# A change to a kernel

A Trainium2 kernel in raw Bass. Each change is traced through the code before it is run; then its result is given, and at the end why.

## The inputs

From the reference program:

~~~python
D_MODEL = 1024
BATCH = 1
SEQ = 256
DEPTH = 2
DEC_BATCH = 8
DEC_SEQ = 8
PAST_LEN = 1024
PAGE_SIZE = 128
D_MIX = D_MODEL
D_A = D_MIX // 2
H_A = 4
DV_A = D_A // H_A
DQK_A = DV_A // 2
D_B = D_MIX - D_A
H_B = 4
DK_B = D_B // H_B
DV_B = D_B // H_B
CONV_W = 4
CHUNK = 64
Q_BLOCK = 128
D_FF = 2816
N_EXPERTS = 8
TOP_K = 2
D_FF_E = 2816
ALPHA = (2 * DEPTH) ** 0.25
BETA_INIT = (8 * DEPTH) ** -0.25
LN_EPS = 1e-5
N_DENSE = (DEPTH + 1) // 2
N_MOE = DEPTH // 2
A_Q = 2 * H_A * DQK_A
A_K = 2 * H_A * DQK_A
A_V = H_A * DV_A
B_QKV = 3 * D_B
B_BETA = H_B
B_DECAY = H_B
B_GATE = D_B
D_IN = A_Q + A_K + A_V + B_QKV + B_BETA + B_DECAY + B_GATE
SPLIT_IDX = (A_Q, A_Q + A_K, A_Q + A_K + A_V, A_Q + A_K + A_V + B_QKV,
             A_Q + A_K + A_V + B_QKV + B_BETA, A_Q + A_K + A_V + B_QKV + B_BETA + B_DECAY)
kernel_name = 'hymba_diffattn_gdn_deepnorm_adaln_step'
~~~

The reference program's inputs, by name, type and shape:

~~~text
x_prompt: float32 [1, 256, 1024]
x_sample: float32 [8, 8, 1024]
cache_k: float32 [2, 80, 128, 4, 128]
cache_v: float32 [2, 80, 128, 4, 128]
state_conv: float32 [2, 8, 3, 1536]
state_delta: float32 [2, 8, 4, 128, 128]
page_table: int32 [8, 8]
c_prompt: float32 [1, 1024]
c_sample: float32 [8, 1024]
w_in: float32 [2, 1024, 3592]
w_out: float32 [2, 1024, 1024]
lam_params: float32 [2, 4, 64]
subln_a: float32 [2, 128]
conv_w: float32 [2, 4, 1536]
a_log: float32 [2, 4]
dt_bias: float32 [2, 4]
norm_b: float32 [2, 128]
ada_w: float32 [2, 1024, 6144]
ada_b: float32 [2, 6144]
ln1_g: float32 [2, 1024]
ln1_b: float32 [2, 1024]
ln2_g: float32 [2, 1024]
ln2_b: float32 [2, 1024]
dense_w_up: float32 [1, 1024, 5632]
dense_w_down: float32 [1, 2816, 1024]
moe_router: float32 [1, 1024, 8]
moe_router_b: float32 [1, 8]
moe_w_up: float32 [1, 8, 1024, 5632]
moe_w_down: float32 [1, 8, 2816, 1024]
~~~

## The kernel

This version passes the check below. Parts that the changes do not touch are left out, as marked.

~~~python
from contextlib import ExitStack
import math
import numpy as np
import concourse.bass as bass
from concourse import mybir
ALU = mybir.AluOpType
ACT = mybir.ActivationFunctionType
AX = mybir.AxisListType
F32 = mybir.dt.float32
I32 = mybir.dt.int32
P = 128
D = 1024
KT = D // P
# ... lines 14 to 17 left out
NTOK = SEQ + NS
DEPTH = 2
H = 4
DQK = 64
PAST = 1024
# ... lines 23 to 31 left out
ALPHA = (2 * DEPTH) ** 0.25
LN_EPS = 1e-5
NEG = -1e30
LAM_INIT = [0.8 - 0.6 * math.exp(-0.3 * l) for l in range(DEPTH)]
SLOPE = [2.0 ** (-8.0 * (h + 1) / H) for h in range(H)]
LEVELS = [1, 2, 4, 8, 16, 32, 64]
# ... lines 38 to 54 stand in the diff
C_ROW = C_LOW + 64
C_IOTA = C_ROW + 3
C_GRP = C_IOTA + NTOK
C_PAIR = C_GRP + 9
C_KQ = C_PAIR + 64
C_QV = C_KQ + 64
NC = C_QV + 8
# ... lines 62 to 79 left out
def constant_tables():
# ... lines 81 to 104 left out
    for qt in range(2):
        q, k = qt * P + np.arange(P)[:, None], np.arange(SEQ)[None, :]
        dp[:, qt] = np.where(q >= k, k - q, NEG)
    ds = (np.arange(PAST)[None, :] - (PAST + rt[:, None])).astype(np.float32)
# ... lines 109 to 118 left out
        self.eng, self.sem, self.n, self.extra, self.start = eng, sem, 0, 0, 0
# ... lines 120 to 128 left out
def trunk_kernel(nc, x_p, x_s, cache_k, cache_v, st_conv, st_delta, ptab, c_p, c_s, w_in, w_out, lam_p,
# ... lines 130 to 132 left out
    with ExitStack() as ctx:
        def sb(name, shape, dt=F32):
            return ctx.enter_context(nc.sbuf_tensor(name, shape, dt))
        def sem(name):
            return ctx.enter_context(nc.semaphore(name))
        ps = ctx.enter_context(nc.psum_tensor("ps", [P, 8, 512], F32))
# ... lines 139 to 151 left out
        mod = sb("mod", [P, DEPTH, 48, 9])
# ... lines 153 to 158 left out
        va = piece(3 * 512).rearrange("p (a n) -> p a n", a=3)
        vrow = piece(4 * P).rearrange("p (a n) -> p a n", a=4)
# ... lines 161 to 165 left out
        kst = piece(3 * 512).rearrange("p (a n) -> p a n", a=3)
        vecT = sb("vecT", [P, 3, P])
        siluC = sb("siluC", [P, KT, 32])
        C = sb("C", [P, NC])
# ... lines 170 to 201 left out
        oA = cut(H * NTOK).rearrange("p (h t) -> p h t", h=H)
        ptr = ptb[:, 0:4, :].rearrange("p a n -> p (a n)").rearrange("p (a n) -> p a n", a=2)
# ... lines 204 to 208 left out
        Gb_e1, bbs1, QK1, XT1, qd1, kd1 = [g4() for _ in range(6)]
# ... lines 210 to 217 left out
        hrow = cut(3 * D).rearrange("p (a n) -> p a n", a=3)
        frow = cut(3 * D).rearrange("p (a n) -> p a n", a=3)
        XE = cut(KT * XN).rearrange("p (k t) -> p k t", k=KT)
        Sel, SelG = [cut(3 * XN).rearrange("p (a t) -> p a t", a=3) for _ in range(2)]
        GT = cut(3 * NTOK).rearrange("p (a t) -> p a t", a=3)
        silB = hT
        at[0] = 0
# ... lines 225 to 230 stand in the diff
            return t.rearrange("p (h t) -> p h t", h=H)[:, :, 0:a]
        s_tab = sem("tables_loaded")
        s_pt = sem("page_table_loaded")
        s_ones = sem("ones_written")
        s_full = [sem(f"chunk_loaded_{i}") for i in range(RING)]
        s_chunk = sem("chunk_done")
        s_vecT = sem("vectors_transposed")
        s_vec = sem("vectors_copied")
        s_xt = sem("x_transposed")
        s_silc = sem("silu_c")
# ... lines 241 to 247 stand in the diff
        s_sq = sem("ln_squared")
        s_var = sem("ln_var")
# ... lines 250 to 281 left out
        s_pO = sem("p_out")
# ... lines 283 to 372 left out
        block = ctx.enter_context(nc.Block())
        def full(pos, e=0):
# ... lines 375 to 380 stand in the diff
        def moe_slot(p, nk, W):
            return ring[:, (POS_MLP[1] + p) % RING, 0:nk * W].rearrange("p (k n) -> p k n", n=W)
        def moe_done(p, i):
            return s_chunk, POS_MLP[1] + p + 1 + i * PAIR_POS
# ... lines 385 to 394 left out
        def classes(eng, i):
            return [eng.value_load(cls[0:1, bass.ds(i + PAIRS * x, 1)], min_val=0, max_val=2) for x in range(2)]
        def wsrc(w, col):
            return w[:, bass.ds(col, CH)].rearrange("(k p) n -> p k n", p=P)
        N_TAB = [0]
        def tables(sp):
            def ld(dst, src):
                N_TAB[0] += 16
                sp.dma_start(dst, src).then_inc(s_tab, 16)
# ... lines 404 to 417 left out
            for l in range(DEPTH):
                ld(wba[:, l * KT:(l + 1) * KT, :], w_in[l][:, 3072:3080].rearrange("(k p) n -> p k n", p=P))
                ld(lamb[:, l, :], lam_p[l:l + 1].rearrange("o a b -> o (a b)").to_broadcast([P, 256]))
                ld(adt[:, 0, l, :], a_log[l:l + 1, :].to_broadcast([P, H]))
                ld(adt[:, 1, l, :], dt_bias[l:l + 1, :].to_broadcast([P, H]))
            ld(wr[:, 0:KT, :], m_r[0].rearrange("(k p) n -> p k n", p=P))
            ld(brb[:], m_rb[0:1, :].to_broadcast([P, NE]))
        N_TABLES = 16 * 26
        @block.sync
        def _(sp):
            tables(sp)
            assert N_TAB[0] == N_TABLES, N_TAB[0]
            sp.dma_start(pt_sb[:], ptab.rearrange("(o a) b -> o (a b)", o=1)).then_inc(s_pt, 16)
            def load(dst, src, pos, e=0, first=False):
# ... lines 432 to 444 stand in the diff
                        p = pos + 2 * j + part
                        load(chunk(p), wsrc(w_up, part * FF + CH * j), p, e)
                for d in range(4):
                    for n, (f0, nf) in enumerate(DN_ROWS):
                        p = pos + 2 * UP + 3 * d + n
                        load(chunk(p)[:, 0:nf, :],
                             w_dn[f0 * P:(f0 + nf) * P, CH * d:CH * (d + 1)].rearrange("(k p) n -> p k n", p=P), p, e)
                for p in range(pos + MLP_CH, pos + MLP_POS):
                    sp.wait_ge(s_chunk, p - RING + 1 + e * MLP_POS)
                    sp.sem_inc(full(p)[0], 16)
            for l in range(DEPTH):
                if l > 0:
                    sp.wait_ge(s_chunk, POS_VO[l - 1] + N_VO)
                sp.dma_start(rowb[0:24, :], st_conv[l].rearrange("s r n -> (s r) n")).then_inc(s_hist, 16)
                for c in range(N_WIN):
# ... lines 460 to 467 stand in the diff
                    sp.wait_ge(s_mB, 3 * l)
                    sp.wait_ge(s_out, 16 * 8 * l)
                def v_pages(s):
                    for p in range(NPG):
                        pg = sp.value_load(pt_sb[0:1, bass.ds(s * NPG + p, 1)], min_val=0, max_val=NPOOL - 1)
                        if l or not isinstance(s, int):
                            sp.wait_ge(s_vd, 64 * l + s * NPG + p - 7)
                        sp.dma_start(vring[:, p, :], cache_v[l, bass.ds(pg, 1)].rearrange("o k h d -> (o k) (h d)")
                                     ).then_inc(s_vf[p], 16)
                v_pages(0)
                with sp.Fori(1, NSEQ) as s:
# ... lines 479 to 481 left out
                else:
                    sp.wait_ge(s_route, 1)
                    with sp.Fori(0, PAIRS) as i:
# ... lines 485 to 487 left out
                        def slot(p, dst, src):
                            sp.wait_ge(s_chunk, POS_MLP[1] + p - RING + 1 + i * PAIR_POS)
                            sp.dma_start(dst, src.rearrange("(k p) n -> p k n", p=P)).then_inc(moe_full(p, i)[0], 16)
# ... lines 491 to 503 left out
        def _(pool):
            link = Chain(pool, s_cp)
            nc.gpsimd.memset(onesm[:], 1.0).then_inc(s_ones, 1)
            nc.gpsimd.memset(mean1[:], 1.0 / D).then_inc(s_ones, 1)
# ... lines 508 to 512 left out
            nc.gpsimd.memset(siluC[:], 0.0).then_inc(s_ones, 1)
            nc.gpsimd.memset(wba[:, DEPTH * KT:, :], 0.0).then_inc(s_ones, 1)
# ... lines 515 to 554 left out
        def _(pe):
            mm, tr = nc.tensor.matmul, nc.tensor.transpose
            def ln(n):
                for k in range(KT):
                    pe.wait_ge(s_lnin, KT * n + k + 1)
                    m = mm(ps[:, 0, 0:NTOK], mean1[:], xT[:, k, :], start=(k == 0), stop=(k == KT - 1))
                m.then_inc(s_mean, 1)
                for k in range(KT):
                    if k % 2 == 0:
                        pe.wait_ge(s_sq, 4 * n + k // 2 + 1)
                    m = mm(ps[:, 1, 0:NTOK], mean1[:], sq[:, k, :], start=(k == 0), stop=(k == KT - 1))
                m.then_inc(s_var, 1)
            def take(pos, e=0):
                pe.wait_ge(*full(pos, e))
                return chunk(pos)
# ... lines 570 to 589 left out
            def up(pos, e, nff, rhs, n):
                for j in range(UP):
# ... lines 592 to 595 left out
                    two_tiles(w, b, rhs, n).then_inc(s_chunk, 1)
                    w = take(pos + 2 * j + 1, e)
                    two_tiles(w, b + 2, rhs, n).then_inc(s_chunk, 1)
                pe.wait_ge(s_ff, nff + UP)
            def dense():
                up(POS_MLP[0], 0, 0, hT, NTOK)
                for d in range(4):
                    for i, (f0, nf) in enumerate(DN_ROWS):
# ... lines 604 to 608 left out
                        m.then_inc(s_chunk, 1 + (MLP_POS - MLP_CH if d == 3 and i == 2 else 0))
# ... lines 610 to 620 left out
            def big_slot(ci, j, i, h):
# ... lines 622 to 640 left out
                if len(halves) == 1:
                    m.then_inc(s_chunk, 1)
                elif h == 1:
                    m.then_inc(s_chunk, 2)
                elif q == 1:
                    m.then_inc(s_bh, 1)
            def small_slot(ci, cj, j, i):
# ... lines 648 to 672 left out
                if len(BIG[ci][0]) == 1:
                    m.then_inc(s_chunk, 1)
            def turn_small(cj, c, i):
                M, G = SMALL[cj]
                bank = 6 + c % 2
# ... lines 678 to 690 left out
            def down_big(ci, d, i):
# ... lines 692 to 699 left out
                m.then_inc(s_chunk, 1)
            def down_small(cj, d, i):
# ... lines 702 to 718 left out
                m.then_inc(s_chunk, 1)
# ... lines 720 to 769 left out
            for b, n in enumerate((100, 96, 64, 72)):
                m = tr(ps[:, 0, b * P:b * P + n], vrow[0:n, b, :], ident[0:n, 0:n])
            m.then_inc(s_vecT, 1)
            for k in range(KT):
                if k >= 4:
                    pe.wait_ge(s_lnin, k - 3)
                for t, (c0, nt) in enumerate(TILES):
# ... lines 777 to 809 stand in the diff
                    m = tr(ps[:, 7, 24 * f:24 * f + 24], rowb[0:24, f * P:(f + 1) * P], ident[0:24, 0:24])
                m.then_inc(s_histT, 1)
                for c in range(N_WIN):
                    w = take(POS_WIN[l] + c)
                    if c == 3:
                        pe.wait_ge(s_histc, l + 1)
                    if c >= 4:
                        pe.wait_ge(s_pev, N_WIN * l + c - 3)
                    two_tiles(w, 2 * (c % 4), hT).then_inc(s_chunk, 1)
                pe.wait_ge(s_pev, N_WIN * (l + 1))
                narrow(wba[:, l * KT:, :], 6)
                for c in range(2):
                    w = take(POS_VO[l] + c)
                    for t, (c0, nt) in enumerate(TILES):
                        for k in range(KT):
                            m = mm(ps[0:nt, 3 * c + t, 0:CH], hT[:, k, c0:c0 + nt], w[:, k, :],
                                   start=(k == 0), stop=(k == KT - 1))
                    m.then_inc(s_chunk, 1)
# ... lines 828 to 834 left out
                pe.wait_ge(s_pev, N_WIN * (l + 1))
# ... lines 836 to 849 left out
                units = [(h, qt) for h in range(H) for qt in range(2)]
                def scores(u):
                    h, qt = units[u]
                    nk = P * (qt + 1)
# ... lines 854 to 859 left out
                    for m_ in range(2):
                        r = slice(64 * m_, 64 * m_ + 64)
                        m = mm(ps[:, 2 * (u % 2) + m_, 0:nk], pA[r, h, qt * P:(qt + 1) * P],
                               pA[r, 4 + h, 0:nk], start=True, stop=True)
                    m.then_inc(s_pS, 1)
                scores(0)
# ... lines 866 to 871 stand in the diff
                    for kb in range(qt + 1):
# ... lines 873 to 885 stand in the diff
                    def turn(n):
                        pe.wait_ge(s_kf[n % 4], 16 * (4 * g + n // 4 + 1))
# ... lines 888 to 953 left out
                def prepare(T):
                    c0, nt = TILES[T]
# ... lines 956 to 1006 left out
                def outputs(T):
                    c0, nt = TILES[T]
# ... lines 1009 to 1073 left out
                levels((2,))
                pe.wait_ge(s_g2c, 17 * l + 17)
                outputs(2)
# ... lines 1077 to 1083 stand in the diff
                h_ready(2 * l + 1)
                if l == 0:
                    dense()
                else:
                    narrow(wr, 7)
                    narrow_rows(DEPTH, 6).then_inc(s_rt, 1)
                    for t, (c0, nt) in enumerate(TILES):
                        for k in range(KT):
                            m = tr(ps[0:nt, 2 * t + k // 4, (k % 4) * P:(k % 4 + 1) * P], hT[:, k, c0:c0 + nt], ident)
                    m.then_inc(s_hrT, 1)
                    pe.wait_ge(s_sel, 1)
                    for t, (c0, nt) in enumerate(TILES):
# ... lines 1096 to 1106 left out
                ln(4 * l + 3)
            pe.wait_ge(s_lnin, KT * 8 + KT)
            for t, (c0, nt) in enumerate(TILES):
                for k in range(KT):
                    m = tr(ps[0:nt, 2 * t + k // 4, (k % 4) * P:(k % 4 + 1) * P], xT[:, k, c0:c0 + nt], ident)
                m.then_inc(s_yT, 1)
        @block.scalar
        def _(act):
            A = nc.scalar.activation
            link = Chain(act, s_ca)
            def ln_stats(n):
                for p in range(4):
                    act.wait_ge(s_xc, 4 * n + p + 1)
                    A(sq[:, 2 * p:2 * p + 2, :], xc[:, 2 * p:2 * p + 2, :], ACT.Square).then_inc(s_sq, 1)
                act.wait_ge(s_var, n + 1)
# ... lines 1122 to 1128 stand in the diff
                      bias=mod[:, l, 24 * half + k, 0:1]).then_inc(s_h, 1)
            def ln_post(n, l, half):
                ln_stats(n)
                for k in range(KT):
                    act.wait_ge(s_xn, 4 * n + k // 2 + 1)
                    c = 32 * half + 8 * l + k
                    A(xT[:, k, :], xc[:, k, :], ACT.Identity, scale=vecT[:, 2, c:c + 1],
                      bias=vecT[:, 2, c + 16:c + 17]).then_inc(s_lnin, 1)
# ... lines 1137 to 1142 left out
            cps = ps[:, 0, 3 * P:3 * P + 72]
            A(vecT[:, 0, 0:100], ps[:, 0, 0:100], ACT.Copy).then_inc(s_vec, 1)
            A(vecT[:, 1, 0:96], ps[:, 0, P:P + 96], ACT.Copy).then_inc(s_vec, 1)
# ... lines 1146 to 1163 stand in the diff
                ln_mod(4 * l, l, 0)
                act.wait_ge(s_histT, l + 1)
                A(pBs[:, :, :, 0:3], ps[:, 7, 0:288].rearrange("p (f s r) -> p f s r", f=12, r=3), ACT.Copy).then_inc(s_histc, 1)
# ... lines 1167 to 1169 left out
                for c in range(N_WIN):
                    act.wait_ge(s_chunk, POS_WIN[l] + c + 1)
                    b = 2 * (c % 4)
                    if c < 4:
                        A(pA[:, 2 * c:2 * c + 2, :], ps[:, b:b + 2, 0:NTOK], ACT.Copy,
                          scale=DQK ** -0.5 if c < 2 else 1.0).then_inc(s_pev, 1)
                    elif c < 10:
                        f = 2 * (c - 4)
                        A(pB[:, f:f + 2, 3:3 + SEQ], ps[:, b:b + 2, 0:SEQ], ACT.Copy)
                        link(A(pBs[:, f:f + 2, :, 3:11], ps[:, b:b + 2, SEQ:NTOK].rearrange("p a (s r) -> p a s r", r=8), ACT.Copy))
# ... lines 1180 to 1206 left out
                for u in range(8):
                    h, qt = u // 2, u % 2
                    nk = P * (qt + 1)
                    act.wait_ge(s_pM, 8 * l + u + 1)
                    for m_ in range(2):
                        m = A(scb[:, u % 2, 512 * m_:512 * m_ + nk], scb[:, u % 2, 512 * m_:512 * m_ + nk], ACT.Exp,
                              bias=small[:, 100 + 4 * (u % 2) + m_:101 + 4 * (u % 2) + m_],
                              accum_out=small[:, 102 + 4 * (u % 2) + m_:103 + 4 * (u % 2) + m_])
# ... lines 1215 to 1226 stand in the diff
                        act.wait_ge(s_sS, NPAIR * l + i)
                    for a in range(2):
                        for m_ in range(2):
                            r = slice(64 * m_, 64 * m_ + 64)
                            m = A(qbd[r, a, :, 16 * a + 8 * m_:16 * a + 8 * m_ + 8],
                                  pA[r, 0:H, bass.ds(SEQ + a * DSEQ + i * (2 * DSEQ), DSEQ)], ACT.Copy)
                    m.then_inc(s_qb, 1)
                def pair_k(i, ns):
                    g = NPAIR * l + i
                    for n in ns:
                        act.wait_ge(s_kt, 16 * g + n + 1)
                        if not (l == 0 and isinstance(i, int) and i == 0 and n < 2):
                            act.wait_ge(s_kmm, 16 * g + n - 1)
                        A(ktb[:, n % 2, :], ps[:, n % 2, :], ACT.Copy).then_inc(s_ktA, 1)
# ... lines 1241 to 1243 left out
                def pair_out(i):
# ... lines 1245 to 1248 left out
                    A(ptb[:, 0:4, :], ps[:, 5, :].rearrange("p (a n) -> p a n", a=4), ACT.Copy).then_inc(s_sTc, 1)
                    for a in range(2):
                        act.wait_ge(s_sV, 2 * g + a + 1)
                        A(ob[:, a, :], ps[:, 7 - 2 * a, 0:P], ACT.Copy).then_inc(s_ob, 1)
                    act.wait_ge(s_oT, g + 1)
                    A(oA[:, :, bass.ds(SEQ + i * (2 * DSEQ), 2 * DSEQ)].rearrange("p h (a t) -> p h a t", a=2),
                      ps[:, 6, 0:64].rearrange("p (a h t) -> p h a t", a=2, h=H), ACT.Copy).then_inc(s_sO, 1)
# ... lines 1256 to 1270 left out
                for h in range(H + 1):
                    if h < H:
                        if h >= 2:
                            act.wait_ge(s_os, H * l + h - 1)
                        A(ctmp[:, h % 2, :], oA[:, h, :], ACT.Square).then_inc(s_oq, 1)
# ... lines 1276 to 1281 left out
                def prepare(T):
                    c0, nt = TILES[T]
# ... lines 1284 to 1296 left out
                def levels(tiles):
                    nt = TILES[tiles[0]][1]
                    for v in range(3 if tiles[0] == 2 else 7):
                        for x, T in enumerate(tiles):
                            i0 = 17 * l + (14 if T == 2 else 0) + len(tiles) * v + x
                            act.wait_ge(s_g1, i0 + 1)
                            A(c3(PREP[T][10], nt)[0:nt], c3(ps[0:nt, LEVEL_BANKS[T][0], :], nt), ACT.Copy).then_inc(s_g1c, 1)
                def outputs(T):
                    c0, nt = TILES[T]
                    n = 3 * l + T
                    smp = T == 2
                    if smp:
                        act.wait_ge(s_kqS, l + 1)
                        act.wait_ge(s_g2c, 17 * l + 17)
                        A(Rsb, ps[:, 1:3, :].rearrange("p b n -> p (b n)"), ACT.Copy).then_inc(s_kqc, 1)
# ... lines 1312 to 1316 left out
                    A(rr[0:nt, :], ps[0:nt, 2, :], ACT.Copy).then_inc(s_gr, 1)
                    act.wait_ge(s_gV, n + 1)
                    A(vn[0:nt, :], ps[0:nt, 3, :], ACT.Copy).then_inc(s_gv, 1)
# ... lines 1320 to 1340 left out
                def silu(pos, e, n0, n, first):
                    for j in range(UP):
                        act.wait_ge(s_chunk, pos + 2 * j + 1 + e * MLP_POS)
# ... lines 1344 to 1346 left out
                def pack(ci, cj, i):
                    N = places(ci, cj)[3]
                    for k in range(KT):
                        act.wait_ge(s_xeT, KT * i + k + 1)
                        A(XE[:, k, 0:N], ps[:, k, 0:N], ACT.Copy).then_inc(s_xe, 1)
# ... lines 1352 to 1375 left out
                def turn_small(cj, c, i):
                    M, G = SMALL[cj]
                    bank = 6 + c % 2
# ... lines 1379 to 1390 left out
                def gate_rows(ci, cj, i):
                    act.wait_ge(*moe_done(DN_POS + 22, i))
                    A(frow[:, 0, :].rearrange("p (b n) -> p b n", b=2), ps[:, 0:2, :], ACT.Copy).then_inc(s_fr, 1)
# ... lines 1394 to 1396 left out
                    for r, nr in enumerate(blocks):
                        act.wait_ge(s_gtT, 6 * i + per * (r + 1))
                        A(GT[0:nr, r, :], ps[0:nr, banks[r], 0:NTOK], ACT.Copy).then_inc(s_gt, per)
# ... lines 1400 to 1412 left out
                else:
                    act.wait_ge(s_out, 16 * 8 * DEPTH)
                    act.wait_ge(s_hrT, 1)
                    for t, (c0, nt) in enumerate(TILES):
                        A(hrow[0:nt, t, :].rearrange("p (a n) -> p a n", a=2), ps[0:nt, 2 * t:2 * t + 2, :], ACT.Copy).then_inc(s_hr, 1)
# ... lines 1418 to 1423 left out
            for t, (c0, nt) in enumerate(TILES):
                act.wait_ge(s_yT, t + 1)
                A(yrow[0:nt, t, :].rearrange("p (a n) -> p a n", a=2), ps[0:nt, 2 * t:2 * t + 2, :], ACT.Copy).then_inc(s_y, 1)
        @block.vector
        def _(dve):
            V = nc.vector
            link = Chain(dve, s_cd)
            def ln(n):
                dve.wait_ge(s_mean, n + 1)
                for p in range(4):
                    V.tensor_tensor(xc[:, 2 * p:2 * p + 2, :], xT[:, 2 * p:2 * p + 2, :],
                                    ps[:, 0:1, 0:NTOK].to_broadcast([P, 2, NTOK]), ALU.subtract).then_inc(s_xc, 1)
                dve.wait_ge(s_rstd, n + 1)
                for p in range(4):
                    V.tensor_tensor(xc[:, 2 * p:2 * p + 2, :], xc[:, 2 * p:2 * p + 2, :],
                                    rstd[:, 0:1, :].to_broadcast([P, 2, NTOK]), ALU.mult).then_inc(s_xn, 1)
            def seqs(t):
                return t.rearrange("p k (s r) -> p k s r", r=DSEQ)
            def per_seq(l, f0, nf):
# ... lines 1443 to 1455 stand in the diff
                t = seqs(ctmp[:, :, 0:NS])
                dve.wait_ge(s_lnin, KT * (4 * l + 2 * half + 1) + k0)
                link(V.tensor_tensor(t, seqs(src[:, :, SEQ:NTOK]), per_seq(l, g0, 2), ALU.mult))
                V.tensor_tensor(xT[:, k0:k0 + 2, SEQ:], xT[:, k0:k0 + 2, SEQ:], ctmp[:, :, 0:NS], ALU.add).then_inc(s_lnin, 2)
            for k in range(KT):
# ... lines 1461 to 1478 stand in the diff
                    m = V.tensor_reduce(lamw[:, a:a + 1], ctmp[:, 0, 0:64], AX.X, ALU.add)
                    if a == 0:
# ... lines 1481 to 1484 left out
                link(V.tensor_scalar(lamc[:, l, 0:1], lamw[:, 4:5], -LAM_INIT[l], None, ALU.add))
                link(V.scalar_tensor_tensor(out=lamc[:, l, 1:2], in0=C[:, C_ROW + 2:C_ROW + 3], scalar=lamc[:, l, 0:1],
# ... lines 1487 to 1493 stand in the diff
                for f in range(12):
                    dve.wait_ge(s_pev, N_WIN * l + 5 + f // 2)
# ... lines 1496 to 1500 left out
                    wc = lambda i: vecT[:, 1, 48 * l + 12 * i + f:48 * l + 12 * i + f + 1]
                    V.tensor_scalar(out_p, pB[:, f, 0:SEQ], wc(0), None, ALU.mult)
                    link(V.tensor_scalar(out_s, smp[:, :, 0:DSEQ], wc(0), None, ALU.mult))
                    for i in range(1, CW):
                        m = V.scalar_tensor_tensor(out=out_p, in0=pB[:, f, i:i + SEQ], scalar=wc(i), in1=out_p, op0=ALU.mult, op1=ALU.add)
                        m = V.scalar_tensor_tensor(out=out_s, in0=smp[:, :, i:i + DSEQ], scalar=wc(i), in1=out_s, op0=ALU.mult, op1=ALU.add)
# ... lines 1507 to 1522 left out
                for c in range(2):
                    dve.wait_ge(s_chunk, POS_VO[l] + c + 1)
# ... lines 1525 to 1533 left out
                V.tensor_copy(kst[0:NS, 2, :], ps[0:NS, 2, :]).then_inc(s_kst, 1)
# ... lines 1535 to 1547 left out
                def p_max(uu):
                    h, qt = uu // 2, uu % 2
                    nk = P * (qt + 1)
                    dve.wait_ge(s_pS, 8 * l + uu + 1)
                    if uu >= 2:
                        dve.wait_ge(s_pT, 8 * l + uu - 1)
                    for m_ in range(2):
                        m = V.scalar_tensor_tensor(out=scb[:, uu % 2, 512 * m_:512 * m_ + nk], in0=dP[:, qt, 0:nk], scalar=SLOPE[h],
                                                   in1=ps[:, 2 * (uu % 2) + m_, 0:nk], op0=ALU.mult, op1=ALU.add)
                    link(m)
                    V.tensor_reduce(small[:, 100 + 4 * (uu % 2):102 + 4 * (uu % 2)],
                                    scb[:, uu % 2, 0:1024].rearrange("p (a n) -> p a n", a=2)[:, :, 0:nk],
                                    AX.X, ALU.max, negate=True).then_inc(s_pM, 1)
                def p_probs(uu):
                    nk = P * (uu % 2 + 1)
                    b = 102 + 4 * (uu % 2)
                    dve.wait_ge(s_pE, 8 * l + uu + 1)
                    link(V.reciprocal(small[:, b:b + 2], small[:, b:b + 2]))
                    link(V.tensor_scalar(small[:, b + 1:b + 2], small[:, b + 1:b + 2], lamc[:, l, 0:1], None, ALU.mult))
                    p1, p2 = scb[:, uu % 2, 0:nk], scb[:, uu % 2, 512:512 + nk]
                    link(V.tensor_scalar(p1, p1, small[:, b:b + 1], None, ALU.mult))
                    V.scalar_tensor_tensor(out=p1, in0=p2, scalar=small[:, b + 1:b + 2], in1=p1, op0=ALU.mult, op1=ALU.add).then_inc(s_pA, 1)
                p_max(0)
# ... lines 1571 to 1577 stand in the diff
                    if l or not (isinstance(i, int) and i == 0):
                        dve.wait_ge(s_sT, g)
                    V.scalar_tensor_tensor(out=scb[:, 0, 0:PAST], in0=dS[:], scalar=C[:, C_ROW:C_ROW + 1],
                                           in1=ps[:, 2:4, :].rearrange("p a n -> p (a n)"), op0=ALU.mult, op1=ALU.add)
                    link(V.scalar_tensor_tensor(out=scb[:, 0, PAST:PAST + NS], in0=dN[:, bass.ds(i, 1), :].rearrange("p o n -> p (o n)"),
                                                scalar=C[:, C_ROW:C_ROW + 1], in1=ps[:, 4, 0:NS], op0=ALU.mult, op1=ALU.add))
# ... lines 1584 to 1588 left out
                    if l or not (isinstance(i, int) and i == 0):
# ... lines 1590 to 1611 left out
                def prepare(T):
                    c0, nt = TILES[T]
# ... lines 1614 to 1650 left out
                def right_side(T):
                    c0, nt = TILES[T]
# ... lines 1653 to 1670 left out
                def sample_states():
# ... lines 1672 to 1684 left out
                    V.tensor_tensor(c3(oG, nt), c3(ps[:, 4, :], nt), c3(qd, nt), ALU.add).then_inc(s_goa, 1)
# ... lines 1686 to 1693 left out
                def mix(T):
                    c0, nt = TILES[T]
# ... lines 1696 to 1698 left out
                    V.scalar_tensor_tensor(out=mixT[:, 4:8, c0:c0 + nt], in0=c3(oG, nt), scalar=vecT[:, 0, 98 + l:99 + l],
                                           in1=pA[:, 8:12, c0:c0 + nt], op0=ALU.mult, op1=ALU.mult).then_inc(s_mB, 1)
# ... lines 1701 to 1716 left out
                    m = V.tensor_copy(kqp[:, h, 0:NSEQ, 8:16], c3(qd, NS)[:, h, :].rearrange("p (s t) -> p s t", t=DSEQ))
                m.then_inc(s_kq, 1)
                right_side(2)
# ... lines 1720 to 1726 stand in the diff
                ln(4 * l + 1)
                ln_mod(4 * l + 2, l, 1)
                dve.wait_ge(s_xa, 2 * l + 2)
                def swiglu(pos, e, n0, n, js):
                    for j in js:
                        dve.wait_ge(s_sil, n0 + j + 1)
                        dve.wait_ge(s_chunk, pos + 2 * j + 2 + e * MLP_POS)
                        b = 4 * (j % 2) + 2
                        V.tensor_tensor(ff[:, 2 * j:2 * j + 2, 0:n], sil[:, j % 2, :, 0:n], ps[:, b:b + 2, 0:n], ALU.mult).then_inc(s_ff, 1)
                def select(ci, cj, eb, es, table, what):
                    so, N = places(ci, cj)[2:4]
                    for t in range(3):
                        for e, c0, c1 in ((eb, 0, so), (es, so, N)):
                            col = lambda w: route[:, w, t, bass.ds(e, 1)]
                            m = V.tensor_scalar(table[:, t, c0:c1], C[:, C_IOTA:C_IOTA + c1 - c0], col(2), col(what), ALU.is_equal, ALU.mult)
# ... lines 1742 to 1795 left out
                def pair(i, final=False):
# ... lines 1797 to 1801 left out
                    for k in range(KT):
                        dve.wait_ge(s_cb, KT * i + k + 1)
                        dve.wait_ge(s_fa, KT * (i + 1))
                        V.tensor_tensor(mixT[:, k, :], mixT[:, k, :], ps[:, k, 0:NTOK], ALU.add).then_inc(s_fa, 1)
                if l == 0:
                    swiglu(POS_MLP[0], 0, 0, NTOK, range(UP))
                    for d in range(4):
                        dve.wait_ge(s_chunk, POS_MLP[0] + 2 * UP + 3 * d + 3)
                        residual(ps[:, 2 * d:2 * d + 2, :], 2 * d, l, 1)
                else:
                    dve.wait_ge(s_nar, DEPTH + 1)
# ... lines 1813 to 1859 left out
                    V.tensor_scalar(order[:], small[:, 16:24], -1.0, None, ALU.add).then_inc(s_route, 1)
# ... lines 1861 to 1866 left out
                    V.tensor_tensor(cls[:], small[:, 32:40], small[:, 40:48], ALU.add).then_inc(s_route, 1)
                    dve.wait_ge(s_out, 16 * 8 * DEPTH)
# ... lines 1869 to 1903 left out
~~~

## The check

Each version is built for the chip and then run in the instruction-level simulator with its race detector on. The run must end, and the outputs must be finite and agree with the reference within bounds. A version can fail by a data race, a semaphore race, a deadlock, NaN or inf, wrong values, a read of memory that it has not written, or a refusal by the build. The simulator fills memory that was never written with NaN and refuses most reads of bytes that still belong to an earlier tile.

## Change 1, to the kernel above

~~~diff
--- before.py
+++ after.py
@@ -38,17 +38,20 @@
 TILES = [(0, 128), (128, 128), (256, 64)]
 RING = 6
 CH = 256
-ADA_CH = 6 * D // CH
+ADA_EARLY = 2 * D // CH
+ADA_LATE = 4 * D // CH
 WIN_COLS = [0, 256, 512, 768] + [1536 + 256 * j for j in range(6)] + [3080, 3336]
 N_WIN = len(WIN_COLS)
-N_VO = 6
+N_VO = 6 + ADA_LATE
 UP = FF // CH
 DN_ROWS = [(0, 8), (8, 8), (16, 6)]
 MLP_CH = 2 * UP + 4 * len(DN_ROWS)
 MLP_POS = 36
-POS_WIN = [2 * ADA_CH, 2 * ADA_CH + N_WIN + N_VO + MLP_POS]
+POS_WIN = [2 * ADA_EARLY, 2 * ADA_EARLY + N_WIN + N_VO + MLP_POS]
 POS_VO = [p + N_WIN for p in POS_WIN]
 POS_MLP = [p + N_VO for p in POS_VO]
+POS_ADA = [p + 2 for p in POS_VO]
+POS_WO = [p + 2 + ADA_LATE for p in POS_VO]
 C_ID, C_TRI, C_TRIS, C_SAME, C_LEV = 0, 128, 256, 320, 384
 C_SEQM = C_LEV + 7 * 128
 C_LOW = C_SEQM + 8
@@ -225,6 +228,7 @@
         ffS = piece(FT * P).rearrange("p (f t) -> p f t", f=FT)
         silS, ffr = [piece(512) for _ in range(2)]
         sil = kst[:, :, :].rearrange("p a n -> p (a n)")[:, 0:4 * NTOK].rearrange("p (b a t) -> p b a t", b=2, a=2)
+        mrow = vrow.rearrange("p a n -> p (a n)").rearrange("p (a n) -> p a n", a=2)
         ident = C[:, C_ID:C_ID + P]
         tri = C[:, C_TRI:C_TRI + P]
         def c3(t, a):
@@ -241,7 +245,6 @@
         s_adE = sem("mod_rows")
         s_adT = sem("mod_turned")
         s_modev = sem("mod_copied")
-        s_mod = sem("mod_ready")
         s_lnin = sem("ln_input")
         s_mean = sem("ln_mean")
         s_xc = sem("ln_centered")
@@ -375,6 +378,15 @@
             return s_full[pos % RING], 16 * (pos // RING + 1) + e * (16 * MLP_POS // RING)
         def chunk(pos):
             return ring[:, pos % RING, :].rearrange("p (k n) -> p k n", n=CH)
+        def ada_chunk(n):
+            if n < 2 * ADA_EARLY:
+                return n // ADA_EARLY, n % ADA_EARLY, n
+            l, c = divmod(n - 2 * ADA_EARLY, ADA_LATE)
+            return l, ADA_EARLY + c, POS_ADA[l] + c
+        def mods(l, half=0, gate=False):
+            if half == 0 and not gate:
+                return s_modev, ADA_EARLY * (l + 1)
+            return s_modev, 2 * ADA_EARLY + ADA_LATE * l + (4 if half == 0 else 16 if gate else 12)
         def moe_full(p, i):
             n = POS_MLP[1] + p
             return s_full[n % RING], 16 * (n // RING + 1) + i * (16 * PAIR_POS // RING)
@@ -432,13 +444,9 @@
                 if not first:
                     sp.wait_ge(s_chunk, pos - RING + 1 + e * MLP_POS)
                 sp.dma_start(dst, src).then_inc(full(pos)[0], 16)
-            for c in range(RING):
-                load(chunk(c), wsrc(ada_w[0], CH * c), c, first=True)
-            for l in range(DEPTH):
-                with sp.Fori(1 if l == 0 else 0, ADA_CH // RING) as i:
-                    for c in range(RING):
-                        sp.wait_ge(s_chunk, ADA_CH * l + c - RING + 1 + i * RING)
-                        sp.dma_start(chunk(c), wsrc(ada_w[l], i * (RING * CH) + CH * c)).then_inc(s_full[c], 16)
+            for n in range(2 * ADA_EARLY):
+                l, c, pos = ada_chunk(n)
+                load(chunk(pos), wsrc(ada_w[l], CH * c), pos, first=n < RING)
             def mlp(w_up, w_dn, pos, e=0):
                 for j in range(UP):
                     for part in range(2):
@@ -460,8 +468,11 @@
                     load(chunk(POS_WIN[l] + c), wsrc(w_in[l], WIN_COLS[c]), POS_WIN[l] + c)
                 for c in range(2):
                     load(chunk(POS_VO[l] + c), wsrc(w_in[l], 1024 + CH * c), POS_VO[l] + c)
+                for c in range(ADA_EARLY, ADA_EARLY + ADA_LATE):
+                    p = POS_ADA[l] + c - ADA_EARLY
+                    load(chunk(p), wsrc(ada_w[l], CH * c), p)
                 for c in range(4):
-                    load(chunk(POS_VO[l] + 2 + c), wsrc(w_out[l], CH * c), POS_VO[l] + 2 + c)
+                    load(chunk(POS_WO[l] + c), wsrc(w_out[l], CH * c), POS_WO[l] + c)
                 if l == 0:
                     sp.wait_ge(s_pt, 16)
                 else:
@@ -777,33 +788,33 @@
                     m = tr(ps[:, 1 + k % 4, c0:c0 + nt], xrow[0:nt, t, k * P:(k + 1) * P], ident[0:nt, 0:nt])
                 m.then_inc(s_xt, 1)
             pe.wait_ge(s_silc, 1)
-            def turn_mod(c, n):
+            def ada_rows(n, bank, c0, copied):
+                w = take(ada_chunk(n)[2])
+                if copied:
+                    pe.wait_ge(s_adE, copied)
+                for k in range(KT):
+                    g = 32 * (k % 4)
+                    m = mm(ps[g:g + 32, bank, c0:c0 + CH], siluC[:, k, :], w[:, k, :], start=(k < 4), stop=(k >= 4))
+                m.then_inc(s_chunk, 1)
+            def ada_turn(n, bank, c0, free):
                 pe.wait_ge(s_adE, n + 1)
-                if not (isinstance(n, int) and n < 2):
-                    pe.wait_ge(s_modev, n - 1)
+                if free:
+                    pe.wait_ge(s_modev, free)
                 for o in range(2):
-                    m = mm(ps[:, 5 * (c % 2), 16 * o:16 * o + 9], kst[:, c % 2, o * P:(o + 1) * P], C[:, C_GRP:C_GRP + 9],
+                    m = mm(ps[:, bank, c0 + 16 * o:c0 + 16 * o + 9], mrow[:, n % 2, o * P:(o + 1) * P], C[:, C_GRP:C_GRP + 9],
                            start=True, stop=True)
                 m.then_inc(s_adT, 1)
-            def ada(i):
-                for c in range(RING):
-                    n = i * RING + c
-                    pe.wait_ge(s_full[c], 16 + 16 * i)
-                    if c >= 2 or not isinstance(i, int):
-                        pe.wait_ge(s_adE, n - 1)
-                    for k in range(KT):
-                        g = 32 * (k % 4)
-                        m = mm(ps[g:g + 32, 6 + c % 2, 0:CH], siluC[:, k, :], chunk(c)[:, k, :], start=(k < 4), stop=(k >= 4))
-                    m.then_inc(s_chunk, 1)
-                    if c >= 1 or not isinstance(i, int):
-                        turn_mod((c - 1) % RING, n - 1)
-            ada(0)
-            with pe.Fori(1, DEPTH * ADA_CH // RING) as i:
-                ada(i)
-            turn_mod(RING - 1, DEPTH * ADA_CH - 1)
-            pe.wait_ge(s_modev, DEPTH * ADA_CH)
+            for n in range(2 * ADA_EARLY):
+                ada_rows(n, 6 + n % 2, 0, max(n - 1, 0))
+                if n >= 1:
+                    ada_turn(n - 1, 5, 0, n - 1)
+                if n == 4:
+                    ln(0)
+            ada_turn(2 * ADA_EARLY - 1, 5, 0, 2 * ADA_EARLY - 1)
+            pe.wait_ge(s_modev, 2 * ADA_EARLY)
             for l in range(DEPTH):
-                ln(4 * l)
+                if l > 0:
+                    ln(4 * l)
                 h_ready(2 * l)
                 pe.wait_ge(s_hist, 16 * (l + 1))
                 for f in range(12):
@@ -866,6 +877,9 @@
                 for u, (h, qt) in enumerate(units):
                     if u + 1 < 8:
                         scores(u + 1)
+                    n = 2 * ADA_EARLY + ADA_LATE * l + 2 * u
+                    ada_rows(n, 6, 0, n)
+                    ada_rows(n + 1, 6, CH, 0)
                     pe.wait_ge(s_pA, 8 * l + u + 1)
                     if u >= 1:
                         pe.wait_ge(s_pTc, 8 * l + u)
@@ -873,13 +887,16 @@
                         m = tr(ps[:, 4, kb * P:(kb + 1) * P], scb[:, u % 2, kb * P:(kb + 1) * P], ident)
                     m.then_inc(s_pT, 1)
                     pe.wait_ge(s_pTc, 8 * l + u + 1)
-                    if u >= 2:
-                        pe.wait_ge(s_pO, 8 * l + u - 1)
+                    if u >= 1:
+                        pe.wait_ge(s_pO, 8 * l + u)
                     for kb in range(qt + 1):
-                        m = mm(ps[:, 5 + u % 2, 0:P], va[:, kb, h * P:(h + 1) * P], ptr[:, u % 2, kb * P:(kb + 1) * P],
+                        m = mm(ps[:, 5, 0:P], va[:, kb, h * P:(h + 1) * P], ptr[:, u % 2, kb * P:(kb + 1) * P],
                                start=(kb == 0), stop=(kb == qt))
                     m.then_inc(s_pV, 1)
+                    ada_turn(n, 7, 0, n)
+                    ada_turn(n + 1, 7, 32, 0)
                 pe.wait_ge(s_pO, 8 * (l + 1))
+                pe.wait_ge(s_modev, 2 * ADA_EARLY + ADA_LATE * (l + 1))
                 def pair_scores(i):
                     g = NPAIR * l + i
                     early = l == 0 and isinstance(i, int) and i == 0
@@ -1077,7 +1094,7 @@
                 pe.wait_ge(s_mB, 3 * (l + 1))
                 pe.wait_ge(s_mA, H * (l + 1))
                 for c in range(4):
-                    w = take(POS_VO[l] + 2 + c)
+                    w = take(POS_WO[l] + c)
                     two_tiles(w, 2 * c, mixT).then_inc(s_chunk, 1)
                 ln(4 * l + 1)
                 ln(4 * l + 2)
@@ -1122,7 +1139,9 @@
                 link(A(lnv[:], ps[:, 1, 0:NTOK], ACT.Ln, bias=cols[:, 0:1]))
                 A(rstd[:, 0, :], lnv[:], ACT.Exp, scale=-0.5).then_inc(s_rstd, 1)
             def ln_mod(n, l, half):
-                ln_stats(n)
+                if n > 0:
+                    ln_stats(n)
+                act.wait_ge(*mods(l, half))
                 for k in range(KT):
                     act.wait_ge(s_xn, 4 * n + k // 2 + 1)
                     A(hT[:, k, 0:SEQ], xc[:, k, 0:SEQ], ACT.Identity, scale=mod[:, l, 24 * half + 8 + k, 0:1],
@@ -1146,18 +1165,16 @@
             A(vecT[:, 2, 0:64], ps[:, 0, 2 * P:2 * P + 64], ACT.Copy).then_inc(s_vec, 1)
             link(A(siluC[:, :, 0:1], cps[:, 0:8].rearrange("p (k o) -> p k o", o=1), ACT.Silu))
             A(siluC[:, :, 1:9], cps[:, 8:72].rearrange("p (s k) -> p k s", k=8), ACT.Silu).then_inc(s_silc, 1)
-            def mod_rows(i):
-                for c in range(RING):
-                    n = i * RING + c
-                    act.wait_ge(s_chunk, n + 1)
-                    if c >= 2 or not isinstance(i, int):
-                        act.wait_ge(s_adT, n - 1)
-                    A(kst[:, c % 2, 0:CH], ps[:, 6 + c % 2, 0:CH], ACT.Copy).then_inc(s_adE, 1)
-            mod_rows(0)
-            with act.Fori(1, DEPTH * ADA_CH // RING) as i:
-                mod_rows(i)
+            def mod_rows(n, bank, c0):
+                act.wait_ge(s_chunk, ada_chunk(n)[2] + (2 if c0 == 0 and bank == 6 and n >= 2 * ADA_EARLY else 1))
+                if n >= 2:
+                    act.wait_ge(s_adT, n - 1)
+                A(mrow[:, n % 2, :], ps[:, bank, c0:c0 + CH], ACT.Copy).then_inc(s_adE, 1)
+            for n in range(2 * ADA_EARLY):
+                mod_rows(n, 6 + n % 2, 0)
+                if n == 4:
+                    ln_stats(0)
             for l in range(DEPTH):
-                act.wait_ge(s_mod, 2 * (l + 1))
                 act.wait_ge(s_vec, 3)
                 act.wait_ge(s_lam, 3 * l + 1)
                 A(lamw[:, 2:4], lamw[:, 0:2], ACT.Exp).then_inc(s_lam, 1)
@@ -1215,12 +1232,15 @@
                         if m_ == 0:
                             link(m)
                     m.then_inc(s_pE, 1)
+                    n = 2 * ADA_EARLY + ADA_LATE * l + 2 * u
+                    mod_rows(n, 6, 0)
+                    mod_rows(n + 1, 6, CH)
                     act.wait_ge(s_pT, 8 * l + u + 1)
                     if u >= 2:
                         act.wait_ge(s_pV, 8 * l + u - 1)
                     A(ptr[:, u % 2, 0:nk], ps[:, 4, 0:nk], ACT.Copy).then_inc(s_pTc, 1)
                     act.wait_ge(s_pV, 8 * l + u + 1)
-                    A(oA[:, h, qt * P:(qt + 1) * P], ps[:, 5 + u % 2, 0:P], ACT.Copy).then_inc(s_pO, 1)
+                    A(oA[:, h, qt * P:(qt + 1) * P], ps[:, 5, 0:P], ACT.Copy).then_inc(s_pO, 1)
                 act.wait_ge(s_qbz, l + 1)
                 def pair_q(i):
                     if l or not (isinstance(i, int) and i == 0):
@@ -1443,13 +1463,17 @@
                 m = mod[:, l, f0:f0 + nf, 1:9].rearrange("p k (s o) -> p k s o", o=1)
                 return m.to_broadcast([P, nf, NSEQ, DSEQ])
             def ln_mod(n, l, half):
-                ln(n)
+                if n > 0:
+                    ln(n)
+                dve.wait_ge(*mods(l, half))
                 dve.wait_ge(s_xn, 4 * (n + 1))
                 link(V.tensor_tensor(seqs(hT[:, :, SEQ:]), seqs(xc[:, :, SEQ:]), per_seq(l, 24 * half + 8, 8), ALU.mult))
                 V.tensor_tensor(seqs(hT[:, :, SEQ:]), seqs(hT[:, :, SEQ:]), per_seq(l, 24 * half, 8), ALU.add).then_inc(s_hs, 1)
                 V.tensor_scalar(xT[:], xT[:], ALPHA, None, ALU.mult).then_inc(s_xa, 1)
             def residual(src, k0, l, half):
                 g0 = 24 * half + 16 + k0
+                if k0 == 0:
+                    dve.wait_ge(*mods(l, half, True))
                 for o in range(2):
                     V.scalar_tensor_tensor(out=xT[:, k0 + o, 0:SEQ], in0=src[:, o, 0:SEQ], scalar=mod[:, l, g0 + o, 0:1],
                                            in1=xT[:, k0 + o, 0:SEQ], op0=ALU.mult, op1=ALU.add)
@@ -1461,18 +1485,18 @@
                 dve.wait_ge(s_xt, k + 1)
                 V.tensor_copy(xT[:, k, :], ps[:, 1 + k % 4, 0:NTOK]).then_inc(s_lnin, 1)
             dve.wait_ge(s_vec, 3)
-            for l in range(DEPTH):
-                with dve.Fori(0, ADA_CH // RING) as i:
-                    for c in range(RING):
-                        dve.wait_ge(s_adT, ADA_CH * l + c + 1 + i * RING)
-                        b = vecT[:, 0, bass.ds(48 * l + 2 * c + i * (2 * RING), 2)].rearrange("p (a o) -> p a o", o=1)
-                        V.tensor_tensor(mod[:, l, bass.ds(2 * c + i * (2 * RING), 2), :],
-                                        ps[:, 5 * (c % 2), 0:32].rearrange("p (a n) -> p a n", a=2)[:, :, 0:9],
-                                        b.to_broadcast([P, 2, 9]), ALU.add).then_inc(s_modev, 1)
-                dve.wait_ge(s_modev, ADA_CH * (l + 1))
-                for half in range(2):
-                    f = 24 * half + 8
-                    V.tensor_scalar(mod[:, l, f:f + 8, :], mod[:, l, f:f + 8, :], 1.0, None, ALU.add).then_inc(s_mod, 1)
+            def mod_add(n, bank, c0):
+                l, c, _ = ada_chunk(n)
+                dve.wait_ge(s_adT, n + 1)
+                V.scalar_tensor_tensor(out=mod[:, l, 2 * c:2 * c + 2, :],
+                                       in0=ps[:, bank, c0:c0 + 32].rearrange("p (a n) -> p a n", a=2)[:, :, 0:9],
+                                       scalar=1.0 if c // 4 in (1, 4) else 0.0,
+                                       in1=vecT[:, 0, 48 * l + 2 * c:48 * l + 2 * c + 2].rearrange("p (a o) -> p a o", o=1).to_broadcast([P, 2, 9]),
+                                       op0=ALU.add, op1=ALU.add).then_inc(s_modev, 1)
+            for n in range(2 * ADA_EARLY):
+                if n == 4:
+                    ln(0)
+                mod_add(n, 5, 0)
             for l in range(DEPTH):
                 for a in range(2):
                     link(V.tensor_tensor(ctmp[:, 0, 0:64], lamb[:, l, 128 * a:128 * a + 64], lamb[:, l, 128 * a + 64:128 * a + 128], ALU.mult))
@@ -1487,7 +1511,6 @@
                                             in1=C[:, C_ROW + 1:C_ROW + 2], op0=ALU.mult, op1=ALU.add))
                 V.tensor_scalar(lamw[:, 5:6], vecT[:, 0, 96 + l:97 + l], 1.0 - LAM_INIT[l], None, ALU.mult).then_inc(s_lam, 1)
                 dve.wait_ge(s_lam, 3 * l + 3)
-                dve.wait_ge(s_mod, 2 * (l + 1))
                 ln_mod(4 * l, l, 0)
                 dve.wait_ge(s_histc, l + 1)
                 link(V.memset(pB[:, :, 0:3], 0.0))
@@ -1571,7 +1594,13 @@
                 for uu in range(8):
                     if uu + 1 < 8:
                         p_max(uu + 1)
+                    n = 2 * ADA_EARLY + ADA_LATE * l + 2 * uu
+                    if uu > 0:
+                        mod_add(n - 2, 7, 0)
+                        mod_add(n - 1, 7, 32)
                     p_probs(uu)
+                mod_add(n, 7, 0)
+                mod_add(n + 1, 7, 32)
                 def pair(i):
                     g = NPAIR * l + i
                     dve.wait_ge(s_sS, g + 1)
@@ -1720,7 +1749,7 @@
                 sample_states()
                 mix(2)
                 for c in range(4):
-                    dve.wait_ge(s_chunk, POS_VO[l] + 2 + c + 1)
+                    dve.wait_ge(s_chunk, POS_WO[l] + c + 1)
                     if c == 0:
                         dve.wait_ge(s_xa, 2 * l + 1)
                     residual(ps[:, 2 * c:2 * c + 2, :], 2 * c, l, 0)
~~~

### Trace

1. Hunks in order.
- Constants: `CH=256`, `ADA_EARLY=8`, `ADA_LATE=16`, `N_WIN=12`, `N_VO=22`. `POS_WIN=[16,86]`, `POS_VO=[28,98]`, `POS_ADA=[30,100]`, `POS_WO=[46,116]`, `POS_MLP=[50,120]`.
- `mrow`: new view of `vrow`, shape [P,2,256].
- `s_mod` removed.
- `ada_chunk`, `mods`: map n to (layer, column chunk, ring position) and to an `s_modev` count.
- SP: 16 early loads; 16 late loads per layer between the V columns and `w_out`.
- PE: `ada_rows`, `ada_turn`; early rows in banks 6/7, turns in bank 5, `ln(0)` at n=4.
- PE prompt loop: late rows in bank 6, turns in bank 7, PV always in bank 5; wait on `s_modev` after it.
- PE and DVE: `w_out` positions become `POS_WO`.
- ACT: `ln_mod` waits on `mods`; `mod_rows` writes `mrow`; `ln_stats(0)` at n=4; late copies in the loop.
- DVE: `ln_mod` and `residual` wait on `mods`; `mod_add` folds in the +1.0; late adds in the loop.

2. Ring counts. The old `POS_MLP[1]` was 48+12+6+36+18=120 and the new one is 120, so `moe_slot` and `moe_full` keep their phase. `POS_MLP[0]=50` is no multiple of 6, but `chunk(pos)` and `full(pos)` both go by `pos % RING`, so slot and count agree. Position 30: slot 0, count 96, loaded after `s_chunk>=25`. PE increments `s_chunk` in position order: 28, 29, then 30..45 in the prompt loop, then 46..49.

3. SP order against PE. The loads of 46..49 wait for `s_chunk>=41..44`, the last two reached at u=6 of the prompt loop (positions 42, 43). `v_pages` follows in SP order and feeds only the sample attention after that loop. The Pool queue's lines 515 to 554 are left out. No cycle appears in the printed lines.

4. `mrow` against `vrow`. PE transposes `vrow` first, then increments `s_vecT`. ACT writes `mrow` only after `s_chunk>=1`, posted by a later matmul. The Trainium skill, "PSUM — Partial Sum Buffer", states that matmuls start and complete in program order, so the reads of `vrow` are over. Later users of `vrow` are not among the printed lines. Reuse of slot `n % 2`: `act.wait_ge(s_adT, n - 1)` means turn n-2 has read it. Every byte of `mrow[:, n%2, :]` is written by the copy before `ada_turn` passes `s_adE>=n+1`.

5. Early phase banks. Rows n go to bank 6+n%2 after `s_adE>=n-1`: the copy of n-2 from that bank is finished. Turn n-1 writes bank 5 after `s_modev>=n-1`, that is after `mod_add(n-2)`. Is bank 0 free for `ln(0)` at n=4? ACT's `cps` reads and `vecT` copies sit in bank 0, but ACT's copies behind them have posted `s_adE>=4` before turn 3, and `s_silc` was awaited. Bank 1 held x transposes k=0 and 4; `s_lnin` reaches 8 before the mean finishes, and the variance matmuls follow.

6. Deadlock at n=4? PE: rows 4, turn 3 (needs `s_adE>=4`, `s_modev>=3`), `ln(0)`. DVE: `mod_add(0..3)` needs `s_adT>=4`, given by turn 3; then `ln(0)` waits for `s_mean`. ACT: `mod_rows(4)` needs `s_chunk>=5`, `s_adT>=3`; then `ln_stats(0)` gets `s_xc`, posts `s_sq`, receives `s_var`, posts `s_rstd`. DVE finishes `ln(0)` and waits for `s_adT>=5`, which turn 4 posts after rows 5. The chain runs through.

7. Values of `mod`. Chunk c fills features 2c, 2c+1. The scale features 8..15 and 32..39 are c=4..7 and 16..19, matching `c // 4 in (1, 4)`. `mods(0)=8`, `mods(1)=16`. For l=0 the first gate (c=8..11) needs 16+4=20; half 1 shift and scale (c=12..19) need 28; the last gate needs 32. For l=1: 36, 44, 48. `mod_add` has one PSUM tensor input and one SBUF input, which is legal. The DVE's own wait on `s_modev` covers its read after write.

8. Late rows in bank 6. `ada_rows(n, 6, 0, n)` waits `s_adE>=n`, so both earlier copies are done. `ada_rows(n+1, 6, CH, 0)` writes columns 256..511. The "PSUM" page warns that a `first_mm` clears the bits of the whole bank on its quadrants. Group n is complete (k=0..7) before group n+1 starts, and data is kept, so nothing is lost. ACT's copy of n waits `s_chunk >= pos+2`: for n=16, 32, after both groups. That line keeps ACT off bank 6 while PE writes it.

9. Is bank 6 free at the first late write, n=16? `narrow(wba[:, l * KT:, :], 6)` is called with a 6 earlier in the layer. Its readers and the waits in lines 828 to 849 and 854 to 859 are largely left out. The printed lines show that the earlier version wrote bank 6 first at u=1, after `s_pA>=2`, while the new write precedes even `s_pA>=1`. What is awaited before `scores(0)` cannot be established, so this stays unproven either way.

10. Late turns in bank 7. `ada_turn(n, 7, 0, n)` waits `s_modev>=n`: `mod_add(n-1)` is done. `ada_turn(n + 1, 7, 32, 0)` has `free=0` and waits only for `s_adE>=n+2`. `mod_add(n, 7, 0)` waits only `s_adT>=n+1`, posted by the first turn. Can the DVE read bank 7 columns 0..24 while PE writes columns 32..56? Take l=0, u=0, n=16. DVE at uu=1 runs `p_max(2)`, which waits `s_pS>=3`. `scores(2)` is issued at PE u=1, after turns 16 and 17, so both turns are complete. For u=5, n=26: uu=6 runs `p_max(7)`, needing `scores(7)` from PE u=6; closed the same way.

11. The last trips. At uu=7 `p_max` is skipped (`uu + 1 < 8` fails). DVE goes from `p_probs(6)`, which posts `s_pA=7`, straight to `mod_add(28, 7, 0)`, waiting `s_adT>=29`. PE at u=6 posts that with turn 28 and immediately issues turn 29 into bank 7, all 128 partitions, since `s_adE>=30` was already met (ACT's copy 29 precedes the `s_pTc` PE awaited). Nothing orders the DVE read of bank 7 against that write. After the loop, `mod_add(30, 7, 0)` against turn 31 has the same gap. The "PSUM" page states that disjoint columns of one bank and quadrant still collide. `mod_rows` guards this case for bank 6 with its `+2`; `mod_add` has no such term.

12. Bank 5. PV at u waits `s_pO>=8l+u`, ACT's copy of u-1. At u=0 the last early reader `mod_add(15)` is covered by `pe.wait_ge(s_modev, 16)`; other users of bank 5 before the loop have their waits in omitted lines. After the loop `s_modev>=32` frees banks 6 and 7 for the sample pairs. On ACT, `mod_rows(16)` needs `s_chunk>=32`, posted before PE waits on `s_pA`, and `s_adT>=16` for n=17 is long met, so no cycle forms.

13. Weighing. Counts, values and deadlock checks close. Step 9 is open and would, if real, also be a bank race. Step 11 is an unordered PE write and DVE read of PSUM bank 7 at n=28/29 and 30/31, present in the printed lines on every build, in layer 0's prompt attention. The forecast is a data race by PSUM bank conflict; a pass is possible only if the detector overlooks disjoint columns.

Verdict before the run: it fails with a data race (chance of passing: 22 in 100).

### Result

The version failed with a data race.

~~~text
PsumBankConflict: PSUM bank conflict (core 0): DVE READ(ps) and the earlier PE WRITE(ps) both use PSUM bank 7, partitions 0-31, and nothing orders them: the earlier instruction is PE instruction #675 and engine DVE is only synchronized with PE instructions through #673.
Prior Instruction I-3143 :  PE Matmult out=[dt.float32@ps_set+3632:[[4096, 128], [1, 9]]] in=[dt.float32@C_set+1675:[[1820, 128], [1, 9]], dt.float32@arena_set+1920:[[6212, 128], [1, 128]]] start_tensor_calc=True stop_tensor_calc=True tile_size=(128, 128) tile_position=(0, 0)  update:S[mod_turned]++1
Current Instruction I-20802 : DVE TensorScalarPtr wait:S[mod_turned]>=29 out=[dt.float32@mod_set+360:[[864, 128], [1, 18]]] in=[dt.float32@ps_set+3584:[[4096, 128], [16, 2], [1, 9]], 0, dt.float32@vecT_set+40:[[384, 128], [1, 2], [0, 9]]] op0=AluOpType.add reverse0=False op1=AluOpType.add reverse1=False apply_transpose=False is_tensor_scalar_addr=False is_scalar_tensor_tensor=True is_tensor_tensor_scan=False negate_second_output=False  update:S[mod_copied]++1
~~~

## Trying a fix

Step 11 found it. `mod_add(28, 7, 0)` is the read at 3584, waiting `mod_turned` >= 29, which covers PE #673; the write at 3632 (3584+32+16), #675, is turn 29's second matmul. The wait must cover both turns, at every pair.

~~~diff
--- before.py
+++ after.py
@@ -1488,5 +1488,5 @@
             def mod_add(n, bank, c0):
                 l, c, _ = ada_chunk(n)
-                dve.wait_ge(s_adT, n + 1)
+                dve.wait_ge(s_adT, n + (2 if bank == 7 and c0 == 0 else 1))
                 V.scalar_tensor_tensor(out=mod[:, l, 2 * c:2 * c + 2, :],
                                        in0=ps[:, bank, c0:c0 + 32].rearrange("p (a n) -> p a n", a=2)[:, :, 0:9],
~~~

Both turns of a pair now precede the first read of bank 7, and the next pair already waits for both adds through `free`. No cycle forms: turn `n + 1` needs ACT's copy, never `mod_add(n)`, and PE posts it before it waits for the next `s_pA`. Early turns keep their count. The remaining risk is a hidden fault at step 9's bank 6, in layer 1, or in left-out uses of `vrow`; a pass is more likely. Chance of passing: 77 in 100.

The patched version passed the check.

The run confirms that the wait removes the reported conflict; the patched version was not run on a chip. The patch is a cure: the added order keeps the DVE off bank 7 until the pair's second turn is over. It gives up the overlap of the first add with that turn. "At every pair" is too wide: for `n` = 16..26 `p_max` already ordered both turns. The wait was missing at `n` = 28 and 30 in layer 0, and at the same trips of layer 1.

## Why change 1 failed

The rule is in the Trainium skill, "PSUM — Partial Sum Buffer": two engines on one bank and quadrant at the same time collide even on disjoint columns.

Before the change, `turn_mod` wrote to `5 * (c % 2)`, so successive turns lay in banks 0 and 5, and each turn from `n` = 2 on waited for `s_modev` at `n - 1`. A count of `n + 1` was then enough for the reader.

On a chip, an overlap would raise `PSUM_COLLISION` and could corrupt `mod`.

The trace in hindsight. Step 11 decided it and holds. Its second pair, n = 30 against turn 31, was not reported, but the same repaired line closes it with a wait for 32.

Steps 3, 4, 9 and 12 rested on left-out lines. The patched version keeps the early write to bank 6 from step 9 and the reuse of `vrow` unchanged, so the checker finds no race there. The guarding lines are not printed, and that pass settles nothing about the chip.

To carry over. When two matmul groups are packed into disjoint columns of one PSUM bank, check that the read of the first is ordered against every write of the second in a shared quadrant: either the reader waits for that write, or the write waits for the reader. Run the final loop trips by hand, where a skipped prefetch can remove a wait that had ordered it by accident.
